# A change to a kernel

A Trainium2 kernel in raw Bass. Each change is traced through the code before it is run; then its result is given, and at the end why.

## The inputs

From the reference program:

~~~python
D_MODEL = 1024
BATCH = 1
SEQ = 256
DEPTH = 1
DEC_BATCH = 8
DEC_SEQ = 1
PAST_LEN = 2048
PAGE_SIZE = 128
CONV_DIM = D_MODEL
CONV_W = 3
HEAD_DIM = 64
N_HEADS = D_MODEL // HEAD_DIM
N_KV = max(N_HEADS // 8, 1)
GROUP = N_HEADS // N_KV
WINDOW = 128
ATTN_BLOCK = 128
ATTN_SCALE = HEAD_DIM ** -0.5
N_BUCKETS = 32
MAX_DISTANCE = 128
NEG_INF = -1e30
N_EXPERTS = 32
TOP_K = 4
D_EXPERT = D_MODEL
SWIGLU_ALPHA = 1.702
SWIGLU_LIMIT = 7.0
MOE_BLOCK = 128
EPS = 1e-5
IN_SPLITS = (CONV_DIM, CONV_DIM, CONV_DIM, N_HEADS * HEAD_DIM, N_KV * HEAD_DIM, N_KV * HEAD_DIM, D_MODEL, D_MODEL)
IN_DIM = sum(IN_SPLITS)
kernel_name = 'hybrid_shortconv_swa_moe_step'
_drawn_inputs = setup_inputs
def setup_inputs(seed: int = 0) -> dict:
    key = jax.random.key(seed)
    ks = jax.random.split(key, 24)
    def nrm(k, shape, s):
        return jax.random.normal(k, shape, jnp.float32) * s
    win_buf = min(WINDOW, PAST_LEN)
    return {
        'x_prompt': nrm(ks[0], (BATCH, SEQ, D_MODEL), 1.0),
        'x_sample': nrm(ks[1], (DEC_BATCH, DEC_SEQ, D_MODEL), 1.0),
        'state_conv': nrm(ks[2], (DEPTH, DEC_BATCH, CONV_W - 1, CONV_DIM), 1.0),
        'cache_k_win': nrm(ks[3], (DEPTH, DEC_BATCH, win_buf, N_KV, HEAD_DIM), 1.0),
        'cache_v_win': nrm(ks[4], (DEPTH, DEC_BATCH, win_buf, N_KV, HEAD_DIM), 1.0),
        'rel_bias': nrm(ks[5], (N_BUCKETS, N_HEADS), 0.5),
        'attn_norm_w': 1.0 + nrm(ks[6], (DEPTH, D_MODEL), 0.01),
        'w_in': nrm(ks[7], (DEPTH, D_MODEL, IN_DIM), D_MODEL ** -0.5),
        'conv_w': nrm(ks[8], (DEPTH, CONV_W, CONV_DIM), CONV_W ** -0.5),
        'q_norm_w': 1.0 + nrm(ks[9], (DEPTH, HEAD_DIM), 0.01),
        'k_norm_w': 1.0 + nrm(ks[10], (DEPTH, HEAD_DIM), 0.01),
        'sinks': nrm(ks[11], (DEPTH, N_HEADS), 0.5),
        'w_out': nrm(ks[12], (DEPTH, D_MODEL, D_MODEL), D_MODEL ** -0.5),
        'ffn_norm_w': 1.0 + nrm(ks[13], (DEPTH, D_MODEL), 0.01),
        'w_router': nrm(ks[14], (DEPTH, D_MODEL, N_EXPERTS), D_MODEL ** -0.5),
        'b_router': nrm(ks[15], (DEPTH, N_EXPERTS), 0.01),
        'w_up': nrm(ks[16], (DEPTH, N_EXPERTS, D_MODEL, 2 * D_EXPERT), D_MODEL ** -0.5),
        'b_up': nrm(ks[17], (DEPTH, N_EXPERTS, 2 * D_EXPERT), 0.01),
        'w_down': nrm(ks[18], (DEPTH, N_EXPERTS, D_EXPERT, D_MODEL), D_EXPERT ** -0.5),
        'b_down': nrm(ks[19], (DEPTH, N_EXPERTS, D_MODEL), 0.01),
    }
def setup_inputs(seed=0):
    import zlib
    import numpy as np
    out = dict(_drawn_inputs(seed))
    spreads = {}
    factors = {'q_norm_w': 8.0,
     'k_norm_w': 4.485,
     'sinks': 41.36,
     'b_up': 8.0,
     'b_down': 8.0,
     'b_router': 2.928}
    for name, (base, spread) in spreads.items():
        noise = np.random.default_rng([zlib.crc32(name.encode()), seed]).standard_normal(out[name].shape)
        drawn = base * np.exp(spread * noise) if base else spread * noise
        out[name] = __import__('jax').numpy.asarray(drawn.astype(out[name].dtype))
    for name, factor in factors.items():
        out[name] = (out[name] * factor).astype(out[name].dtype)
    return out
~~~

## The kernel

This version passes the check below. Parts that the changes do not touch are left out, as marked.

~~~python
from contextlib import ExitStack
import numpy as np
import concourse.bass as bass
from concourse import mybir
from concourse.alu_op_type import AluOpType as ALU
F32 = mybir.dt.float32
BF16 = mybir.dt.bfloat16
I32 = mybir.dt.int32
ACT = mybir.ActivationFunctionType
AX = mybir.AxisListType
D = 1024
SEQ, DEC = 256, 8
NT = SEQ + DEC
KT = D // 128
# ... lines 15 to 20 stand in the diff
EPS = 1e-5
NEG = -1e30
ALPHA, LIMIT = 1.702, 7.0
TOK = [(0, 128), (128, 128), (256, DEC)]
CAP = 64
PASSES = -(-NT // CAP)
PAIRS = NE // 2
# ... lines 28 to 32 left out
UP_CHUNKS, DOWN_CHUNKS = 4, 2
PAIR_CHUNKS = UP_CHUNKS + DOWN_CHUNKS
# ... lines 35 to 41 left out
ODD, EVEN = 0, -PAIR_CHUNKS
# ... lines 43 to 47 left out
def place(c):
    return (c + 3) % SLOTS
# ... lines 50 to 56 stand in the diff
    p = np.arange(128)
    c[:, C_ID:C_ID + 128] = np.eye(128)
    c[:, C_BLK:C_BLK + 128] = (p[:, None] // HD) == (p[None, :] // HD)
    c[:, C_TRI:C_TRI + 128] = p[:, None] < p[None, :]
    c[:, C_ONE:C_ONE + 128] = 1.0
    c[:, C_IOTA:C_IOTA + CAP + 1] = np.arange(CAP + 1)
    rel = np.arange(128)
    exact = NBUCKET // 2
    far = exact + (np.log(np.maximum(rel, 1).astype(np.float32) / np.float32(exact))
                   / np.float32(np.log(MAXDIST / exact)) * np.float32(NBUCKET - exact)).astype(np.int32)
# ... lines 67 to 74 stand in the diff
    groups = [("q", 0), ("q", 1), ("cg", 0), ("xin", 0), ("bg", 0), ("gc", 0),
              ("cg", 1), ("xin", 1), ("bg", 1), ("gc", 1), ("ga", 0), ("ga", 1)]
    for c, (kind, half) in enumerate(groups):
        tiles += [(kind, c + 1, j, 4 * half + j) for j in range(4)]
    return tiles
TILES = tile_list()
CHUNK_COL = {"q": QC, "cg": CG, "xin": XIN, "bg": BG, "gc": GC, "ga": GA}
UNITS = [(0, 0), (1, 0), (1, 4), (0, 4)]
# ... lines 83 to 91 left out
def plan():
    after = {n: [] for n in range(len(TILES))}
# ... lines 94 to 97 left out
    after[3].append(("square_in", 2))
    for j in range(1, 9, 2):
        after[j + 3] += [("squares", j), ("qknorm", j)]
        after[j + 4].append(("qknorm", j + 1))
        for d in (2, 3):
            if j + d < 9:
                after[j + 1 + d].append(("square_in", j + d))
# ... lines 105 to 119 stand in the diff
        after[39 + n].append(("split", n))
    steps = [("anorm", 0), ("s_cols", 0)]
    for n in range(len(TILES)):
        steps.append(("tile", n))
        steps += after[n]
    return steps
STEPS = plan()
V_TURNED, K_TURNED, CACHE_TURNED, CONV_TURNED = 1, 2, 3, 4
TURNS = [(0, 0), (1, 0), (0, 1), (1, 1)]
RAW_TILES = 2
COLS = [(2, 0, 8), (0, 0, 4), (0, 4, 4), (1, 0, 4), (1, 4, 2), (1, 6, 2)]
BRANCH = [("out", (2, 0)), ("out", (0, 0)), ("x_cols", 0), ("rms", 2), ("out", (0, 1)), ("x_cols", 1), ("logits", 2),
          ("s_split", 0), ("out", (1, 0)), ("x_cols", 2), ("rms", 0), ("part", (0, 0, 5)), ("groups", 0), ("x_cols", 3),
# ... lines 133 to 141 stand in the diff
    FILL[_s] = _n
PRE_FILLS = _n
# ... lines 144 to 158 left out
    def __init__(self, sem, base=0):
        self.sem, self.n = sem, base
# ... lines 161 to 163 left out
def build(nc, x_prompt, x_sample, state_conv, cache_k, cache_v, rel_bias, attn_norm_w, w_in, conv_w, q_norm_w,
          k_norm_w, sinks, w_out, ffn_norm_w, w_router, b_router, w_up, b_up, w_down, b_down, consts,
          y_prompt, y_sample, conv_prompt, k_prompt, v_prompt, conv_sample, k_sample, v_sample):
    with ExitStack() as ctx:
        def sb(name, shape, dt=F32):
            return ctx.enter_context(nc.sbuf_tensor(name, shape, dt))
        def sem(name):
            return ctx.enter_context(nc.semaphore(name))
        ring = sb("ring", [128, SLOTS, SLOT])
        x = sb("x", [128, 3, D])
        hn = sb("hn", [128, 3, D])
        cst = sb("cst", [128, C_N])
        rows = sb("rows", [128, 128])
        cols = sb("cols", [128, V_N])
        rb = sb("rb", [NBUCKET, NH])
# ... lines 179 to 192 stand in the diff
        flag = sb("flag", [1, 4], I32)
        AREA = 8 * NT * 4 + KT * (NT + 2) + 2 * NT + 3 * 2048
        area = sb("area", [128, AREA])
# ... lines 196 to 202 left out
        one = Area(0)
        hT = one.take(KT * NT).rearrange("p (k n) -> p k n", k=KT)
        yc = one.take(KT * NT).rearrange("p (k n) -> p k n", k=KT)
        ya = one.take(KT * NT).rearrange("p (k n) -> p k n", k=KT)
# ... lines 207 to 209 left out
        qT = one.take(KT * NT).rearrange("p (k n) -> p k n", k=KT)
        xw = qT
        rstd = tmp[:, 1, :]
        squares = [tmp[:, 0, :], tmp[:, 1, :], rt[:]]
        table = one.take(2048).rearrange("p (h s) -> p h s", h=8)
        prob = one.take(2048).rearrange("p (h s) -> p h s", h=8)
        probT = one.take(2048).rearrange("p (b h q) -> p b h q", b=2, h=8)
        hn_flat = hn[:].rearrange("p m d -> p (m d)")
        k_cache = ya.rearrange("p k n -> p (k n)")[:, 0:1024].rearrange("p (b f) -> p b f", b=DEC)
# ... lines 219 to 224 stand in the diff
        v_blocks = yc[:, 1, 0:SEQ]
        k_last, v_last = yc[:, 2, 0:128], yc[:, 2, 128:256]
        k_new, v_new = yc[:, 3, 0:32], yc[:, 3, 32:64]
        conv_blocks = hn[:, 1, 0:KT * 32]
        sprobT = sb("sprobT", [128, 128])
        stage = [hn[:, 0, :], conv_row[:]]
        xrow = conv_row
# ... lines 232 to 292 left out
        t32 = sb("t32", [128, 3, NE])
        gate = sb("gate", [128, 3, NE])
        rank = sb("rank", [128, NE])
        top8 = sb("top8", [128, 3, 8])
        flag_f32 = sb("flag_f32", [1, 1])
# ... lines 298 to 309 stand in the diff
        consts_loaded = sem("consts_loaded")
        anorm_loaded = sem("anorm_loaded")
# ... lines 312 to 326 left out
        misc_full = sem("misc_full")
        misc_free = sem("misc_free")
# ... lines 329 to 344 left out
        sink_col_loaded = sem("sink_col_loaded")
        sq_ready = sem("sq_ready")
        qk_normed = sem("qk_normed")
# ... lines 348 to 353 stand in the diff
        v_moved = sem("v_moved")
        kv_stored = sem("kv_stored")
        blocks_turned = sem("blocks_turned")
# ... lines 357 to 361 left out
        staging_cleared = sem("staging_cleared")
        prob_moved = sem("prob_moved")
        probT_ready = sem("probT_ready")
        sexp_in = sem("sexp_in")
        sexp_done = sem("sexp_done")
        sprob_ready = sem("sprob_ready")
# ... lines 368 to 442 left out
        def _(sp):
# ... lines 444 to 538 left out
            for b in range(PAIR_CHUNKS):
                turn = PAIR_CHUNKS + b
# ... lines 541 to 556 left out
            for b in range(PAIR_CHUNKS):
                turn = 2 * PAIR_CHUNKS * (PAIRS // 2 - 1) + ODD + b
# ... lines 559 to 589 left out
            for q in (2, 3):
                f = slice(256 * q, 256 * q + 256)
                sp.dma_start(y_sample.rearrange("b t d -> (b t) d")[:, f],
                             sample_out[32 * q:32 * q + DEC, :]).then_inc(final_stored, 16)
# ... lines 594 to 604 left out
        def _(pool):
            pool.wait_ge(cleared, 1)
            for q in range(4):
# ... lines 608 to 614 stand in the diff
                                       [[128, 32], [32 * 128, 4 * DEC], [1, 32]])).then_inc(k_cache_loaded, 16)
            pool.dma_start(w_router_sb, w_router.rearrange("(k p) e -> p k e", p=128)).then_inc(wr_loaded, 16)
            pool.dma_start(brouter[:], bass.AP(b_router.tensor, b_router.offset, [[0, 128], [1, NE]])).then_inc(wr_loaded, 16)
            pool.dma_start(fnorm[:].rearrange("p (q r) -> p q r", r=ROWS),
                           ffn_norm_w.rearrange("(q p r) -> p q r", p=128, r=ROWS)).then_inc(fnorm_loaded, 16)
            pool.wait_ge(rev_stored, 16)
# ... lines 621 to 629 stand in the diff
            pool.dma_start(k_sample[0, :, 0:WIN - 1].rearrange("b s h d -> b (s h d)"),
                           cache_k[:, 1:WIN].rearrange("b s h d -> b (s h d)")).then_inc(stored, 16)
            pool.dma_start(v_sample[0, :, 0:WIN - 1].rearrange("b s h d -> b (s h d)"),
                           cache_v[:, 1:WIN].rearrange("b s h d -> b (s h d)")).then_inc(stored, 16)
            pool.wait_ge(blocks_turned, V_TURNED)
            pool.wait_ge(v_cache_loaded, 16)
            for q in range(4):
                pool.dma_start(v_cache[0:1, :, 32 * q:32 * q + 32], v_new[32 * q + 24:32 * q + 32]).then_inc(vnew_loaded, 16)
# ... lines 638 to 641 left out
            pool.wait_ge(blocks_turned, K_TURNED)
# ... lines 643 to 649 left out
            def move_blocks(u):
                pool.wait_ge(prob_ready, u + 1)
                if u:
                    pool.wait_ge(probT_ready, u)
                for b, qi, kj in moves(u):
                    dst = stage[b][32 * kj:32 * kj + 32].rearrange("p (h a c) -> p h a c", h=8, a=4)[:, :, qi]
                    src = prob[32 * qi:32 * qi + 32, :, 128 * b + 32 * kj:128 * b + 32 * kj + 32]
# ... lines 657 to 674 stand in the diff
                pool.dma_start(conv_prompt[0, 0].rearrange("j (t q r) -> q j t r", q=4, r=32)[q], old).then_inc(stored, 16)
                pool.dma_start(conv_sample[0, :, 1, :].rearrange("b (t q r) -> q b t r", q=4, r=32)[q], new).then_inc(stored, 16)
            pool.wait_ge(misc_free, FILL["values", 3])
            pool.wait_ge(bias_cast, SPLITS)
            for c in range(3):
                rows_ = slice(32 * c, 32 * c + 32)
                for q in range(4):
                    part = slice(32 * q, 32 * q + 32)
                    pool.dma_start(bias_up[rows_, 512 * q:512 * q + 512], up_parts[part, c]).then_inc(bias_moved, 16)
                    pool.dma_start(bias_down[rows_, 256 * q:256 * q + 256], down_parts[c][part]).then_inc(bias_moved, 16)
            pool.wait_ge(stored, 16 * 11)
        @block.scalar
        def _(act):
            act.dma_start(x[:, 1, 0:512], x_prompt[0, 128:256, 0:512]).then_inc(x_loaded[1][0], 16)
            act.dma_start(ident, consts[:, C_ID:C_ID + 128]).then_inc(ident_loaded, 16)
# ... lines 690 to 699 left out
            def raw_columns(h):
                act.wait_ge(x_halves, 2 * h + 2)
                for k in range(4):
                    o = 1024 + 512 * h + 128 * k
                    ins = nc.scalar.activation(xw[:, 4 * h + k, 128:256], pA[:, o:o + 128], ACT.Copy,
                                               scale=cols[:, V_ANORM + 4 * h + k:V_ANORM + 4 * h + k + 1])
                ins.then_inc(raw_act, 1)
            act.wait_ge(misc_free, FILL["anorm", 0])
            raw_columns(0)
            raw_columns(1)
            act.wait_ge(x_loaded[1][1], 16)
# ... lines 711 to 717 stand in the diff
            sigs = 0
            for what, a in STEPS:
                if what == "square_in":
                    act.wait_ge(tile_free_dve, 1 if a == 0 else a + 2)
                    if a >= 3:
                        act.wait_ge(qk_normed, a - 2)
                    src = kT if a == 0 else qT[:, a - 1, :]
                    nc.scalar.activation(squares[a % 3], src, ACT.Square).then_inc(sq_ready, 1)
                elif what == "qknorm":
                    act.wait_ge(misc_free, FILL["squares" if a else "square", a - (a + 1) % 2 if a else 0])
                    nc.scalar.activation(squares[a % 3], squares[a % 3], ACT.Sqrt).then_inc(rt_out, 1)
                elif what == "tile":
# ... lines 730 to 733 left out
                    elif kind in ("gc", "ga"):
# ... lines 735 to 737 left out
                        else:
                            act.wait_ge(qk_normed, 9)
# ... lines 740 to 742 left out
                elif what == "exp":
                    keys = WIN * (UNITS[a][0] + 1)
                    act.wait_ge(prob_biased, a + 1)
                    for h in range(8):
                        nc.scalar.activation(prob[:, h, 0:keys], prob[:, h, 0:keys], ACT.Exp,
                                             bias=stat[:, 16 + h:17 + h], accum_out=stat[:, 24 + h:25 + h])
                    nc.scalar.activation(stat[:, 32:40], stat[:, 32:40], ACT.Exp).then_inc(exp_done, 1)
                elif what == "split":
                    if a == 0:
                        act.wait_ge(bias_loaded, 16 * 8)
                        act.wait_ge(probT_ready, 3)
                    else:
# ... lines 755 to 764 stand in the diff
                    a, half = a
                    r = TOK[a][1]
# ... lines 767 to 770 left out
                    for h in ((0, 1) if a == 2 else (half,)):
# ... lines 772 to 774 left out
                        ins = nc.scalar.activation(hn[0:r, a, f], x[0:r, a, f], ACT.Square,
                                                   accum_out=stat[0:r, 2 * a + h:2 * a + h + 1])
                    if h == 1:
                        ins.then_inc(norm_sq, 1)
                elif what == "half":
# ... lines 780 to 782 left out
                    ins = nc.scalar.activation(hn[:, 1, f], x[:, 1, f], ACT.Square, accum_out=stat[:, 3 + a:4 + a])
# ... lines 784 to 793 left out
            for n, a in enumerate((2, 0, 1)):
                r = TOK[a][1]
                act.wait_ge(ex_in, n + 1)
                nc.scalar.activation(gate[0:r, a, :], lg[0:r, a, :], ACT.Exp,
                                     bias=stat[0:r, 52 + a:53 + a]).then_inc(ex_out, 1)
# ... lines 799 to 802 left out
            def hn_split(n):
                m, h = HN_HALVES[n]
                src = hn[:, m, 512 * h:512 * h + 512]
# ... lines 806 to 876 left out
        def _(dve):
            V = nc.vector
            step = Count(dve_step)
            def link(ins):
                ins.then_inc(dve_step, 1)
                dve.wait_ge(dve_step, step.next())
            misc = Count(misc_full)
            def misc_bank():
                n = misc.next()
                dve.wait_ge(misc_full, n)
                return pM[:, (n - 1) % 2, :]
# ... lines 888 to 895 left out
            def columns(n):
                m, k0, nk = COLS[n]
                t0, r = TOK[m]
                src = misc_bank()[:, 0:nk * r].rearrange("p (k n) -> p k n", k=nk)
# ... lines 900 to 910 left out
            for what, a in STEPS:
# ... lines 912 to 914 left out
                elif what == "s_cols":
                    weighted(0, KT, SEQ, DEC, misc_bank()[:, 0:KT * DEC]).then_inc(misc_free, 1)
# ... lines 917 to 919 left out
                    ins = squared(1)
# ... lines 921 to 924 left out
                    link(V.tensor_tensor(stat[:, 8:11], stat[:, 0:3], stat[:, 3:6], ALU.add))
                    V.tensor_scalar(stat[:, 8:11], stat[:, 8:11], 1.0 / D, EPS, ALU.mult, ALU.add).then_inc(norm_in, 1)
                    dve.wait_ge(norm_rt, 1)
                    V.reciprocal(stat[:, 12:15], stat[:, 8:11]).then_inc(norm_inv, 1)
                elif what == "vectors":
                    V.tensor_copy(cols[:, V_FNORM:], misc_bank()[:, V_FNORM:V_N]).then_inc(misc_free, 1)
                    dve.wait_ge(misc_free, FILL["vectors", 0])
# ... lines 932 to 938 stand in the diff
                    if a == 0:
                        V.tensor_copy(rstd, misc_bank()[:, 0:NT]).then_inc(misc_free, 1)
                        dve.wait_ge(misc_free, FILL["rstd", 0])
                    if kind in ("k", "q", "v"):
                        dve.wait_ge(tile_full, a + 1)
                        dst = {"k": kT, "v": vT, "q": qT[:, t, :]}[kind]
                        if a < RAW_TILES:
                            V.tensor_tensor(dst, src, rstd, ALU.mult).then_inc(tile_free_dve, 1)
                        else:
                            V.tensor_copy(dst, src).then_inc(tile_free_dve, 1)
# ... lines 949 to 991 left out
                elif what == "squares":
                    V.tensor_scalar(squares[a % 3], misc_bank()[:, 0:NT], 1.0 / HD, EPS, ALU.mult,
                                    ALU.add).then_inc(misc_free, 1)
                    b = misc_bank()
                    for h in range(2):
                        ins = V.tensor_scalar(squares[(a + 1) % 3][HD * h:HD * h + HD], b[HD - HD * h:2 * HD - HD * h, 0:NT],
                                              1.0 / HD, EPS, ALU.mult, ALU.add)
                    ins.then_inc(misc_free, 1)
                elif what == "qknorm":
                    rt_ = squares[a % 3]
                    dve.wait_ge(rt_out, a + 1)
                    link(V.reciprocal(rt_, rt_))
                    dst, w = (kT, V_KN) if a == 0 else (qT[:, a - 1, :], V_QN)
                    ins = V.scalar_tensor_tensor(out=dst, in0=dst, scalar=cols[:, w:w + 1], in1=rt_,
                                                 op0=ALU.mult, op1=ALU.mult)
                    if a == 0:
                        link(ins)
                        ins = V.tensor_copy(kR[:], kT[:, 0:SEQ][:, ::-1])
                    ins.then_inc(qk_normed, 1)
                elif what == "v_rows":
                    V.transpose(v_blocks, vR)
                    V.transpose(v_last, vT[:, 128:256])
                    V.transpose(v_new, vT[:, NT - 32:NT]).then_inc(blocks_turned, 1)
                elif what == "k_rows":
                    dve.wait_ge(qk_normed, 1)
                    V.transpose(k_last, kT[:, 128:256])
                    V.transpose(k_new, kT[:, NT - 32:NT]).then_inc(blocks_turned, 1)
                elif what == "state_cols":
                    dve.wait_ge(state_loaded, 16 * 4)
# ... lines 1021 to 1031 stand in the diff
                    link(V.transpose(k_cacheT.rearrange("p b s -> p (b s)"), k_cache.rearrange("p b f -> p (b f)")))
                    V.tensor_copy(k_cacheT[:, :, 0], kT[:, SEQ:NT]).then_inc(blocks_turned, 1)
                elif what == "bias":
                    q, t0 = UNITS[a]
                    keys = WIN * (q + 1)
# ... lines 1037 to 1040 left out
                    for kv in range(NKV):
                        ins = V.scalar_tensor_tensor(
# ... lines 1043 to 1047 left out
                elif what == "peak":
                    q, t0 = UNITS[a]
                    keys = WIN * (q + 1)
# ... lines 1051 to 1059 left out
                elif what == "norm":
                    keys = WIN * (UNITS[a][0] + 1)
# ... lines 1062 to 1064 left out
                    for h in range(8):
                        ins = V.tensor_scalar(prob[:, h, 0:keys], prob[:, h, 0:keys], stat[:, 40 + h:41 + h], None,
                                              ALU.mult)
                    ins.then_inc(prob_ready, 1)
                elif what == "turn":
                    dve.wait_ge(prob_moved, MOVED[a])
                    for b in range(UNITS[a][0] + 1):
                        ins = V.transpose(probT[:, b].rearrange("p h q -> p (h q)"), stage[b])
                    ins.then_inc(probT_ready, 1)
                elif what == "values":
                    q, t0 = UNITS[a]
                    b = misc_bank()
                    dst = ya[:].rearrange("p (kv j) n -> p kv j n", kv=NKV)
# ... lines 1078 to 1106 stand in the diff
                    V.tensor_tensor(raw_down, raw_down, down_parts[a], ALU.subtract).then_inc(bias_left, 1)
                elif what == "conv_rows":
                    V.transpose(conv_blocks.rearrange("p (t r) -> p t r", r=32),
                                cx[:, :, SEQ - 22:SEQ + 2 + DEC]).then_inc(blocks_turned, 1)
            V.tensor_copy(count_w.rearrange("p a n -> p (a n)"), cst[:, C_TRI:C_TRI + 256])
            dve.wait_ge(wr_loaded, 32)
            for k in range(KT):
                ins = V.tensor_scalar(w_router_sb[:, k, :], w_router_sb[:, k, :],
                                      cols[:, V_FNORM + k:V_FNORM + k + 1], None, ALU.mult)
            ins.then_inc(wr_ready, 1)
            def select(i):
                return V.tensor_copy(sel[0:96], cst[0:96, C_SEL:C_SEL + NE + 2][:, bass.ds(i * 2, 2)].unsqueeze(2)
                                     .to_broadcast([96, 2, CAP])).then_inc(sel_ready, 1)
# ... lines 1120 to 1124 left out
            for what, a in BRANCH:
                if what == "out":
                    a, half = a
                    r = TOK[a][1]
                    for h in ((0, 1) if a == 2 else (half,)):
# ... lines 1130 to 1139 left out
                        for j in range(4):
                            ins = V.tensor_tensor(xs, pB[32 * j:32 * j + DEC, h, :], xs, ALU.add)
# ... lines 1142 to 1180 left out
                elif what == "count":
# ... lines 1182 to 1188 left out
                    if a == 0:
# ... lines 1190 to 1192 left out
                        for j in range(3):
                            ins = V.tensor_scalar(s_pos[32 * j:32 * j + DEC, 0:NE], t32[0:DEC, 2, :], -1.0, None, ALU.add)
# ... lines 1195 to 1266 left out
                def link(ins):
                    nonlocal n
                    n += 1
                    ins.then_inc(dve_step, 1)
                    dve.wait_ge(dve_step, LINKS * g + (step0 + n))
# ... lines 1272 to 1422 left out
        def _(pe):
            fills = Count(misc_full)
            def misc_bank():
                if fills.n >= 2:
                    pe.wait_ge(misc_free, fills.n - 1)
                return pM[:, (fills.next() - 1) % 2, :]
            def matmul(out, w, m, start=True, stop=True):
                return pe.matmul(out, w, m, start=start, stop=stop, skip_group_check=True)
            def tr(out, src):
                return pe.transpose(out, src, ident[0:src.shape[0], 0:src.shape[0]])
# ... lines 1433 to 1445 left out
            for what, a in STEPS:
# ... lines 1447 to 1511 left out
                elif what == "square":
# ... lines 1513 to 1516 left out
                    matmul(b[:, 0:NT], cst[:, C_BLK:C_BLK + 128], squares[0]).then_inc(misc_full, 1)
                elif what == "squares":
                    b = [misc_bank(), misc_bank()]
                    pe.wait_ge(sq_ready, a + 2)
                    for h in range(2):
                        s = slice(HD * h, HD * h + HD)
                        for i in range(2):
                            c = HD * (h ^ i)
# ... lines 1525 to 1537 stand in the diff
                    pe.wait_ge(qk_normed, 9 if t0 else 5)
                    if a:
                        pe.wait_ge(prob_biased, a)
                    for t in range(4):
                        for kv in range(NKV):
                            s = slice(HD * kv, HD * kv + HD)
# ... lines 1544 to 1547 left out
                elif what == "values":
# ... lines 1549 to 1552 left out
                    for kv in range(NKV):
                        for b in range(q + 1):
                            for odd in range(2):
                                mm = matmul(o[HD * odd:HD * odd + HD, 256 * kv:256 * kv + 256],
                                            v_row[:, b + 1 - q, HD * kv:HD * kv + HD],
                                            probT[:, b, 4 * kv + odd:4 * kv + 4:2, :],
# ... lines 1559 to 1593 stand in the diff
            def out_part(a, n, k0, k1):
                w = ring[:, place(W_IN_CHUNKS + n), :].rearrange("p (k n) -> p k n", k=KT)
# ... lines 1596 to 2052 left out
def kernel(**inputs):
# ... lines 2054 to 2061 left out
        args.append(ap[0] if name in _BY_LAYER else ap)
    arrays["in_consts"] = constants()
    args.append(nc.dram_tensor("in_consts", (128, C_N), F32, kind="ExternalInput").ap())
    for n, shape in enumerate(_OUTS):
        args.append(nc.dram_tensor(f"out_{n}", shape, F32, kind="ExternalOutput").ap())
# ... lines 2067 to 2069 left out
~~~

## The check

Each version is built for the chip and then run in the instruction-level simulator with its race detector on. The run must end, and the outputs must be finite and agree with the reference within bounds. A version can fail by a data race, a semaphore race, a deadlock, NaN or inf, wrong values, a read of memory that it has not written, or a refusal by the build. The simulator fills memory that was never written with NaN and refuses most reads of bytes that still belong to an earlier tile. The race detector takes semaphore waits and drains, with what follows from them, as order. Queue order serves between TensorE's matmuls and transposes, except in the row-tile case below; on another engine it does not order a compute instruction's write after an earlier compute instruction's read, whatever the distance. It also counts as data races, when nothing orders them, two engines on one PSUM bank and 32-partition quadrant, reads included; two matmuls from different row tiles of one tiling mode into one bank and quadrant; and two Pool instructions in which different Q7 cores both read or both write the same 16 partitions, the cores being counted from each operand's start partition. A wait on an engine's compute instruction covers its earlier compute instructions. Most reads of SBUF or PSUM bytes last written under another tensor's name are refused, padding included.

## Change 1, to the kernel above

~~~diff
--- before.py
+++ after.py
@@ -15,6 +15,7 @@
 HD, NKV, GROUP = 64, 2, 8
 NH = NKV * GROUP
 WIN = 128
+REV = 4 * WIN + 1
 NBUCKET, MAXDIST = 32, 128
 NE, TOPK = 32, 4
 FF = 1024
@@ -50,7 +51,7 @@
 def filled(c):
     return sum(32 * (n > 0) for n in range(c + 1) if n % SLOTS == c % SLOTS)
 XIN, BG, CG, QC, KC_, VC_, GC, GA = 0, 1024, 2048, 3072, 4096, 4224, 4352, 5376
-C_ID, C_IOTA, C_SEL, C_BLK, C_TRI, C_ONE, C_BUCKET, C_HEAD, C_N = 0, 128, 193, 227, 355, 483, 611, 739, 867
+C_ID, C_IOTA, C_SEL, C_BLK, C_TRI, C_ONE, C_BUCKET, C_N = 0, 128, 193, 227, 355, 483, 611, 739
 V_ANORM, V_FNORM, V_CONV, V_QN, V_KN, V_N = 0, 8, 16, 40, 41, 42
 def constants():
     c = np.zeros((128, C_N), np.float32)
@@ -67,8 +68,6 @@
     bucket = np.where(rel < exact, rel, np.minimum(far, NBUCKET - 1))
     c[0:NBUCKET, C_BUCKET:C_BUCKET + 128] = bucket[None, :] == np.arange(NBUCKET)[:, None]
     c[:, C_SEL:C_SEL + NE + 2] = (p[:, None] % NE) == np.arange(NE + 2)[None, :] % NE
-    head = (p // 64) * GROUP + p % GROUP
-    c[0:NH, C_HEAD:C_HEAD + 128] = head[None, :] == np.arange(NH)[:, None]
     return c
 def tile_list():
     tiles = [("k", 0, 0, 0), ("v", 0, 1, 0)]
@@ -105,15 +104,14 @@
     after[3].append(("v_rows", 0))
     after[5].append(("k_rows", 0))
     after[5].append(("state_cols", 0))
-    after[7].append(("sample_table", 0))
     after[7].append(("cache_cols", 0))
     for n in range(len(TILES)):
         for what in ("turn", "scores", "bias", "peak", "exp", "norm", "values"):
             for u, at in enumerate(UNIT_STEPS):
                 if at[("scores", "bias", "peak", "exp", "norm", "turn", "values").index(what)] == n:
                     after[n].append((what, u))
-    for n, what, part in ((15, "s_scores", 0), (16, "s_bias", 0), (18, "s_norm", 0),
-                          (21, "s_turn", 0), (24, "s_values", 0), (31, "s_values", 1)):
+    for n, what, part in ((15, "s_scores", 0), (16, "s_exp", 0), (18, "s_norm", 0),
+                          (21, "s_turn", 0), (24, "s_values", 0)):
         after[n].append((what, part))
     after[36].append(("conv_rows", 0))
     for n in range(SPLITS):
@@ -133,9 +131,9 @@
           ("logits", 0), ("part", (0, 5, KT)), ("half", 0), ("part", (1, 0, 3)), ("count", 0), ("part", (1, 3, 6)),
           ("x_cols", 4), ("part", (1, 6, KT)), ("half", 1), ("ahead", 1), ("x_cols", 5), ("rms", 1), ("logits", 1),
           ("gather", 1), ("count", 1), ("gather", 2)]
-FILLS_OF = {"half": 0, "tile": 0, "square_in": 0, "split": 0, "qknorm": 0, "scores": 0, "bias": 0, "exp": 0, "norm": 0, "turn": 0, "peak": 0, "s_norm": 0, "out": 0, "rms": 0,
+FILLS_OF = {"half": 0, "tile": 0, "square_in": 0, "split": 0, "qknorm": 0, "scores": 0, "bias": 0, "exp": 0, "norm": 0, "turn": 0, "peak": 0, "s_norm": 0, "s_exp": 0, "out": 0, "rms": 0,
             "v_rows": 0, "k_rows": 0, "state_cols": 0, "cache_cols": 0, "conv_rows": 0,
-            "s_split": 0, "part": 0, "ahead": 0, "gather": 0, "s_scores": 2, "squares": 2}
+            "s_split": 0, "part": 0, "ahead": 0, "gather": 0, "squares": 2}
 FILL, _n = {}, 0
 for _s in STEPS + BRANCH + [("x_turn", n) for n in range(4)]:
     _n += FILLS_OF.get(_s[0], 1)
@@ -179,14 +177,11 @@
         brouter = sb("brouter", [128, NE])
         fnorm = sb("fnorm", [128, KT])
         sink = sb("sink", [128, NKV, GROUP])
-        sink_col = sb("sink_col", [NH, 1])
-        ssink = sb("ssink", [128, 1])
         conv_row = sb("conv_row", [128, D])
         state_c = sb("state_c", [128, KT, DEC, 2])
         keys = sb("keys", [128, 1024])
         v_row = keys[:, 0:384].rearrange("p (m f) -> p m f", m=3)
         kR = keys[:, 640:896]
-        sprob = keys[:, 896:1024]
         tmp = sb("tmp", [128, 2, NT])
         rt = sb("rt", [128, NT])
         stat = sb("stat", [128, 64])
@@ -219,6 +214,9 @@
         v_cache = hn_flat[:, 1024:2048].rearrange("p (b f) -> p b f", b=DEC)
         k_cacheT = hn_flat[:, 2048:3072].rearrange("p (b s) -> p b s", b=DEC)
         stab = sb("stab", [128, WIN])
+        s_table = conv_row[:, 512:512 + NKV * (WIN + 1)].rearrange("p (kv s) -> p kv s", kv=NKV)
+        s_prob = hn[:, 2, 0:512].rearrange("p (kv m s) -> p kv m s", kv=NKV, m=2)
+        s_probT = hn[:, 2, 512:1024].rearrange("p (kv m r) -> p kv m r", kv=NKV, m=2)
         state_rows = conv_row[:, 0:KT * 32]
         state_blocks = conv_row[:, KT * 32:2 * KT * 32]
         vR = yc[:, 0, 0:SEQ]
@@ -298,12 +296,14 @@
         zeros = table.rearrange("p h s -> p (h s)")[:, 0:256].bitcast(BF16)
         rev_sb = prob.rearrange("p h s -> p (h s)")[0:NH, 0:3 * WIN]
         rev_down = prob.rearrange("p h s -> p (h s)")[0:NH, 3 * WIN:4 * WIN]
+        rev_sink = prob.rearrange("p h s -> p (h s)")[0:NH, 4 * WIN:REV]
+        rev_all = prob.rearrange("p h s -> p (h s)")[0:NH, 0:REV]
         ident = cst[:, C_ID:C_ID + 128]
         pA = ctx.enter_context(nc.psum_tensor("pA", [128, 2048], F32))
         pB = ctx.enter_context(nc.psum_tensor("pB", [128, 2, 512], F32))
         pM = ctx.enter_context(nc.psum_tensor("pM", [128, 2, 512], F32))
         early_sig = pM[:, (PRE_FILLS + 1) % 2, :]
-        rev_dram = nc.dram_tensor("rev_scratch", (NH, 3 * WIN), F32, kind="Internal")
+        rev_dram = nc.dram_tensor("rev_scratch", (NH, REV), F32, kind="Internal")
         x_loaded = [[sem(f"x_loaded{m}{h}") for h in range(2)] for m in range(2)]
         x_sample_loaded = sem("x_sample_loaded")
         ident_loaded = sem("ident_loaded")
@@ -348,6 +348,7 @@
         rt_out = sem("rt_out")
         rev_stored = sem("rev_stored")
         table_loaded = sem("table_loaded")
+        s_table_loaded = sem("s_table_loaded")
         k_cache_loaded = sem("k_cache_loaded")
         v_cache_loaded = sem("v_cache_loaded")
         vnew_loaded = sem("vnew_loaded")
@@ -608,7 +609,8 @@
                 pool.dma_start(state_rows[32 * q:32 * q + 2 * DEC].rearrange("p (t r) -> p t r", r=32),
                                state_conv.rearrange("b j (t q r) -> q (b j) t r", q=4, r=32)[q]).then_inc(state_loaded, 16)
             pool.wait_ge(misc_free, FILL["bias_table", 0])
-            pool.dma_start(rev_dram[:, :], rev_sb).then_inc(rev_stored, 16)
+            pool.wait_ge(sink_col_loaded, 16)
+            pool.dma_start(rev_dram[:, :], rev_all).then_inc(rev_stored, 16)
             for q in range(4):
                 pool.dma_start(k_cache[32 * q:32 * q + 32].rearrange("p b (a r) -> p (b a) r", r=32),
                                bass.AP(cache_k.tensor, cache_k.offset + 32 * q,
@@ -621,9 +623,13 @@
             def load_table(t0):
                 for kv in range(NKV):
                     h0 = kv * GROUP + t0
-                    src = bass.AP(rev_dram, h0 * 3 * WIN, [[1, 128], [3 * WIN, 4], [1, 2 * WIN]])
+                    src = bass.AP(rev_dram, h0 * REV, [[1, 128], [REV, 4], [1, 2 * WIN]])
                     pool.dma_start(table[:, 4 * kv:4 * kv + 4, :], src).then_inc(table_loaded, 16)
             load_table(0)
+            for kv in range(NKV):
+                for g in range(4):
+                    src = bass.AP(rev_dram, kv * GROUP * REV + 3 * WIN, [[REV, GROUP], [0, 4], [1, WIN + 1]])
+                    pool.dma_start(s_table[32 * g:32 * g + 32, kv, :], src).then_inc(s_table_loaded, 16)
             pool.wait_ge(norm_in, 1)
             pool.dma_start(v_cache, cache_v.rearrange("b s h d -> s b (h d)")).then_inc(v_cache_loaded, 16)
             pool.dma_start(conv_sample[0, :, 0, :], state_conv[:, 1, :]).then_inc(stored, 16)
@@ -657,18 +663,20 @@
                     pool.dma_start(dst, src).then_inc(prob_moved, 16)
             pool.wait_ge(norm_in, 1)
             nc.gpsimd.memset(stage[0], 0.0).then_inc(staging_cleared, 1)
-            pool.wait_ge(blocks_turned, CACHE_TURNED)
+            pool.wait_ge(staging_cleared, 1)
+            move_blocks(0)
+            pool.wait_ge(sexp_in, 1)
             nc.gpsimd.memset(stage[1], 0.0).then_inc(staging_cleared, 1)
             pool.wait_ge(staging_cleared, 2)
-            move_blocks(0)
             pool.wait_ge(prob_biased, 2)
             load_table(4)
-            pool.wait_ge(misc_free, FILL["s_scores", 0])
+            move_blocks(1)
+            pool.wait_ge(misc_free, FILL["s_values", 0])
             for q in range(4):
                 pool.dma_start(raw_up[32 * q:32 * q + 32], b_up[:, 512 * q:512 * q + 512]).then_inc(bias_loaded, 16)
                 pool.dma_start(raw_down[32 * q:32 * q + 32], b_down[:, 256 * q:256 * q + 256]).then_inc(bias_loaded, 16)
-            for u in (1, 2, 3):
-                move_blocks(u)
+            move_blocks(2)
+            move_blocks(3)
             pool.wait_ge(blocks_turned, CONV_TURNED)
             for q in range(4):
                 old, new = (conv_blocks[32 * q + a:32 * q + b].rearrange("p (t r) -> p t r", r=32) for a, b in ((22, 24), (24, 32)))
@@ -711,7 +719,7 @@
             nc.scalar.activation(hn[:, 1, 512:D], x[:, 1, 512:D], ACT.Square, accum_out=stat[:, 4:5]).then_inc(norm_sq, 1)
             act.wait_ge(norm_in, 1)
             nc.scalar.activation(stat[:, 8:11], stat[:, 8:11], ACT.Sqrt).then_inc(norm_rt, 1)
-            act.dma_start(sink_col[:], sinks.rearrange("(h a) -> h a", a=1)).then_inc(sink_col_loaded, 16)
+            act.dma_start(rev_sink, sinks.rearrange("(h a) -> h a", a=1)).then_inc(sink_col_loaded, 16)
             for kv in range(NKV):
                 act.dma_start(sink[:, kv, :],
                               bass.AP(sinks.tensor, sinks.offset + kv * GROUP, [[0, 128], [1, GROUP]])).then_inc(sink_loaded, 16)
@@ -755,10 +763,12 @@
                         act.wait_ge(bias_left, a)
                     nc.scalar.activation(up_parts[:, a], raw_up, ACT.Copy)
                     nc.scalar.activation(down_parts[a], raw_down, ACT.Copy).then_inc(bias_cast, 1)
-                elif what == "s_bias":
+                elif what == "s_exp":
                     act.wait_ge(sexp_in, 1)
-                    nc.scalar.activation(sprob[:], sprob[:], ACT.Exp, bias=stat[:, 48:49], accum_out=stat[:, 49:50])
-                    nc.scalar.activation(stat[:, 50:51], stat[:, 50:51], ACT.Exp).then_inc(sexp_done, 1)
+                    for r in range(4):
+                        row = s_prob[:, r // 2, r % 2]
+                        nc.scalar.activation(row, row, ACT.Exp, bias=stat[:, 48 + r:49 + r], accum_out=stat[:, 52 + r:53 + r])
+                    nc.scalar.activation(stat[:, 56:60], stat[:, 56:60], ACT.Exp).then_inc(sexp_done, 1)
             halves = norms = 0
             for what, a in BRANCH:
                 if what == "out":
@@ -932,7 +942,8 @@
                 elif what == "bias_table":
                     b = misc_bank()
                     link(V.tensor_copy(rev_sb[:, WIN - 1:2 * WIN - 1], b[0:NH, 0:128]))
-                    V.tensor_copy(rev_down, rev_sb[:, 2 * WIN - 2:WIN - 2:-1]).then_inc(misc_free, 1)
+                    V.tensor_copy(rev_down[:, 0:1], rev_sb[:, WIN - 1:WIN])
+                    V.tensor_copy(rev_down[:, 1:WIN], rev_sb[:, 2 * WIN - 2:WIN - 1:-1]).then_inc(misc_free, 1)
                 elif what == "tile":
                     kind, _, _, t = TILES[a]
                     src = pB[:, a % 2, 0:NT]
@@ -1021,11 +1032,6 @@
                     link(V.transpose(state_blocks, state_rows))
                     V.tensor_copy(state_c[:].rearrange("p k b j -> p k (b j)"),
                                   state_blocks.rearrange("p (k s) -> p k s", k=KT)[:, :, 0:2 * DEC])
-                elif what == "sample_table":
-                    b = misc_bank()
-                    V.tensor_copy(stab[:, 1:WIN], b[:, 0:WIN - 1])
-                    V.tensor_copy(stab[:, 0:1], b[:, WIN - 1:WIN])
-                    V.tensor_copy(ssink[:], b[:, 128:129]).then_inc(misc_free, 1)
                 elif what == "cache_cols":
                     dve.wait_ge(k_cache_loaded, 16 * 4)
                     dve.wait_ge(qk_normed, 1)
@@ -1078,29 +1084,37 @@
                     V.tensor_copy(dst[:, :, t0 // 2:t0 // 2 + 2, 128 * q:128 * q + 128],
                                   b.rearrange("p (kv j n) -> p kv j n", kv=NKV, j=2)).then_inc(misc_free, 1)
                 elif what == "s_scores":
+                    b = misc_bank()
+                    dve.wait_ge(s_table_loaded, 16 * 8)
+                    scores_ = b.rearrange("p (kv m s) -> p kv m s", kv=NKV, m=2)
                     for kv in range(NKV):
-                        V.tensor_copy(sprobT[:, 64 * kv:64 * kv + 64], misc_bank()[:, 0:64]).then_inc(misc_free, 1)
-                elif what == "s_bias":
-                    b = misc_bank()
-                    dve.wait_ge(misc_free, FILL["sample_table", 0])
-                    V.scalar_tensor_tensor(out=sprob[:], in0=b[:, 0:128], scalar=HD ** -0.5, in1=stab[:],
-                                           op0=ALU.mult, op1=ALU.add).then_inc(misc_free, 1)
+                        ins = V.scalar_tensor_tensor(out=s_prob[:, kv], in0=scores_[:, kv], scalar=HD ** -0.5,
+                                                     in1=s_table[:, kv, 0:WIN].unsqueeze(1).to_broadcast([128, 2, WIN]),
+                                                     op0=ALU.mult, op1=ALU.add)
+                    ins.then_inc(misc_free, 1)
                     dve.wait_ge(misc_free, misc.n)
-                    link(V.tensor_reduce(stat[:, 48:49], sprob[:], AX.X, ALU.max))
-                    link(V.tensor_tensor(stat[:, 48:49], stat[:, 48:49], ssink[:], ALU.max))
-                    link(V.tensor_scalar(stat[:, 48:49], stat[:, 48:49], -1.0, None, ALU.mult))
-                    V.tensor_tensor(stat[:, 50:51], stat[:, 48:49], ssink[:], ALU.add).then_inc(sexp_in, 1)
+                    m = stat[:, 48:52].rearrange("p (kv m) -> p kv m", kv=NKV)
+                    sinks_ = s_table[:, :, WIN:WIN + 1].to_broadcast([128, NKV, 2])
+                    link(V.tensor_reduce(stat[:, 48:52], s_prob.rearrange("p kv m s -> p (kv m) s"), AX.X, ALU.max))
+                    link(V.tensor_tensor(m, m, sinks_, ALU.max))
+                    link(V.tensor_scalar(stat[:, 48:52], stat[:, 48:52], -1.0, None, ALU.mult))
+                    V.tensor_tensor(stat[:, 56:60].rearrange("p (kv m) -> p kv m", kv=NKV), m, sinks_, ALU.add).then_inc(sexp_in, 1)
                 elif what == "s_norm":
                     dve.wait_ge(sexp_done, 1)
-                    link(V.tensor_tensor(stat[:, 49:50], stat[:, 49:50], stat[:, 50:51], ALU.add))
-                    link(V.reciprocal(stat[:, 51:52], stat[:, 49:50]))
-                    V.tensor_scalar(sprob[:], sprob[:], stat[:, 51:52], None, ALU.mult).then_inc(sprob_ready, 1)
+                    link(V.tensor_tensor(stat[:, 52:56], stat[:, 52:56], stat[:, 56:60], ALU.add))
+                    link(V.reciprocal(stat[:, 52:56], stat[:, 52:56]))
+                    rows_ = s_prob.rearrange("p kv m s -> p (kv m) s")
+                    V.tensor_tensor(rows_, rows_, stat[:, 52:56].unsqueeze(2).to_broadcast([128, 4, WIN]),
+                                    ALU.mult).then_inc(sprob_ready, 1)
                 elif what == "s_turn":
-                    V.tensor_copy(sprobT[:], misc_bank()[:, 0:128]).then_inc(misc_free, 1)
+                    V.tensor_copy(s_probT.rearrange("p kv m r -> p (kv m r)"), misc_bank()).then_inc(misc_free, 1)
                 elif what == "s_values":
                     b = misc_bank()
-                    V.tensor_copy(ya[:, :, SEQ + 4 * a:SEQ + 4 * a + 4].rearrange("p t b -> p b t"),
-                                  b[:, 0:32].rearrange("p (b t) -> p b t", b=4)).then_inc(misc_free, 1)
+                    for kv in range(NKV):
+                        src = b[HD * kv:HD * kv + HD, 0:64].rearrange("p (n j o) -> p o j n", j=4, o=2)
+                        for odd in range(2):
+                            ins = V.tensor_copy(ya[HD * odd:HD * odd + HD, 4 * kv:4 * kv + 4, SEQ:], src[:, odd])
+                    ins.then_inc(misc_free, 1)
                 elif what == "split" and a < SPLITS - 1:
                     dve.wait_ge(bias_cast, a + 1)
                     V.tensor_tensor(raw_up, raw_up, up_parts[:, a], ALU.subtract)
@@ -1525,13 +1539,6 @@
                             mm = matmul(b[i][c:c + HD, 0:NT], cst[s, C_ONE:C_ONE + HD], squares[(a + i) % 3][s])
                             if h:
                                 mm.then_inc(misc_full, 1)
-                elif what == "sample_table":
-                    b = misc_bank()
-                    pe.wait_ge(misc_free, FILL["bias_table", 0])
-                    pe.wait_ge(sink_col_loaded, 16)
-                    heads = cst[0:NH, C_HEAD:C_HEAD + 128]
-                    matmul(b[:, 0:128], heads, rev_down)
-                    matmul(b[:, 128:129], heads, sink_col[:]).then_inc(misc_full, 1)
                 elif what == "scores":
                     q, t0 = UNITS[a]
                     keys = WIN * (q + 1)
@@ -1559,35 +1566,33 @@
                                             start=(b == 0), stop=(b == q))
                     mm.then_inc(misc_full, 1)
                 elif what == "s_scores":
-                    banks = [misc_bank() for kv in range(NKV)]
+                    b = misc_bank()
                     pe.wait_ge(qk_normed, 9)
                     pe.wait_ge(blocks_turned, CACHE_TURNED)
-                    for n in range(DEC):
-                        for kv in range(NKV):
-                            s = slice(HD * kv, HD * kv + HD)
-                            mm = matmul(banks[kv][:, 8 * n:8 * n + 8], k_cacheT[s, n, :], qT[s, :, SEQ + n])
-                            if n == DEC - 1:
-                                mm.then_inc(misc_full, 1)
-                elif what == "s_bias":
-                    b = misc_bank()
-                    pe.wait_ge(misc_free, fills.n - 1)
-                    tr(b[:, 0:128], sprobT[:]).then_inc(misc_full, 1)
+                    for m in range(2):
+                        for g in range(4):
+                            for kv in range(NKV):
+                                s = slice(HD * kv, HD * kv + HD)
+                                o = WIN * (2 * kv + m)
+                                n = SEQ + 4 * m
+                                mm = matmul(b[32 * g:32 * g + 32, o:o + WIN], qT[s, :, n:n + 4], k_cacheT[s, 4 * m + g, :])
+                    mm.then_inc(misc_full, 1)
                 elif what == "s_turn":
                     b = misc_bank()
                     pe.wait_ge(sprob_ready, 1)
-                    tr(b[:, 0:128], sprob[:]).then_inc(misc_full, 1)
+                    for r in range(4):
+                        mm = tr(b[:, 128 * r:128 * r + 128], s_prob[:, r // 2, r % 2])
+                    mm.then_inc(misc_full, 1)
                 elif what == "s_values":
                     b = misc_bank()
                     pe.wait_ge(misc_free, fills.n - 1)
                     pe.wait_ge(v_cache_loaded, 16)
                     pe.wait_ge(vnew_loaded, 16 * 4)
-                    for n in range(4 * a, 4 * a + 4):
+                    for n in range(DEC):
+                        g = n % 4
                         for kv in range(NKV):
-                            for odd in range(2):
-                                o = 64 * kv + 8 * n
-                                c = 8 * (n % 4) + 4 * kv
-                                mm = matmul(b[HD * odd:HD * odd + HD, c:c + 4],
-                                            v_cache[:, n, HD * kv:HD * kv + HD], sprobT[:, o + odd:o + 8:2])
+                            mm = matmul(b[HD * kv:HD * kv + HD, 8 * n:8 * n + 8], v_cache[:, n, HD * kv:HD * kv + HD],
+                                        s_probT[:, kv, n // 4, 33 * g:32 * g + 32:4])
                     mm.then_inc(misc_full, 1)
             pe.wait_ge(probT_ready, len(UNITS))
             pe.wait_ge(tile_free_act, ACT_TILES[len(TILES)])
~~~

### Trace

1. Hunks in diff order.
- Constants: `REV = 513`; `C_HEAD` dropped, `C_N` becomes 739.
- Plan: `sample_table`, `s_bias` and `("s_values", 1)` leave; `s_exp` enters at 16.
- `FILLS_OF`: `s_exp` 0; `s_scores` falls from 2 to the default 1.
- Buffers: `sink_col`, `ssink`, `sprob` go; `s_table` (conv_row 512..769), `s_prob` (hn[:,2,0:512]), `s_probT` (hn[:,2,512:1024]) come.
- `rev_sink`, `rev_all`, wider `rev_dram`; semaphore `s_table_loaded`.
- Pool: waits `sink_col_loaded`, stores `rev_all`, eight `s_table` DMAs, reordered clears and block moves.
- ACT: sink DMA goes to `rev_sink`; `s_exp` makes five activations on `s_prob` and stat 48..59.
- DVE: `rev_down` in two copies; new `s_scores`, `s_norm`, `s_turn`, `s_values`.
- PE: `sample_table` gone; `s_scores` into one pM bank with 32-row outputs; four transposes; `s_values` in one fill.

2. Reversed table. Does rotating `rev_down` keep the key order? The old `stab[0]` took `rev_down[127]`, which is rev_sb[127], and `stab[i]` took rev_sb[255-i]. The new first copy writes rev_sb[127] at 0. The slice `2 * WIN - 2:WIN - 1:-1` runs 254 down to 128, 127 elements, filling 1..127 with rev_sb[255-i]. The values are equal. The linked first copy precedes both reads, and `misc_free` on the second copy covers the first. Values close.

3. Store and reload. `rev_all` spans columns 0..512: table 0..383, `rev_down` 384..511, sink 512. Pool waits for `FILL["bias_table", 0]` and `sink_col_loaded` 16, so both writers are covered before the store; `rev_stored` precedes the loads. The initial fill of `rev_sb` is left out. For an `s_table` load the source is `[[REV, 8], [0, 4], [1, 129]]`, so row 4t+j of each 32-row group holds head 8*kv+t, with the sink in column 128. DVE waits for 16 * 8, the total of eight loads. The source repeats elements, which the Trainium skill's DMA page permits for a source; the destination names each element once.

4. Fill counts. Old sample fills: 1 + 2 + 1 + 1 + 2 = 7. New: 1 + 1 + 1 = 3. The difference of 4 is even, so the bank `early_sig` picks with `(PRE_FILLS + 1) % 2` keeps its parity. PE and DVE each take one bank per `s_scores`, `s_turn`, `s_values`. Counts agree.

5. Overlap of `s_prob` with `k_cacheT`. The latter is hn_flat 2048..3071, which is exactly hn[:,2]. Does DVE write `s_prob` while PE still reads keys? DVE calls `misc_bank()`, which waits for the increment of the last score matmul; that covers PE's earlier reads. `s_probT` is written after `s_turn` has filled its bank, later still. Both are views of `hn`, so no name changes. Closed by `mm.then_inc(misc_full, 1)`.

6. Staging. stage[1] is all of conv_row, including `s_table` and the state areas. Its memset now waits for `sexp_in` 1, set by the last DVE reader of `s_table`; the state reads on DVE come earlier in the same queue. Unit 0 is (0, 0), and its turn uses `range(1)`, so only stage[0] is needed, cleared under `staging_cleared` 1. The bias loads wait for `FILL["s_values", 0]`; whether `turn` 2 comes early enough to make a cycle depends on `UNIT_STEPS`, which is left out. No verdict rests there.

7. PE `s_scores`. One bank: `b = misc_bank()` is `pM[:, i, :]`, 512 fp32, one 2 KiB bank. Trips:
- m=0, g=0, kv=0: s = 0:64, output b[0:32, 0:128], weights qT[0:64, :, 256:260], K=64, M=32.
- m=0, g=0, kv=1: s = 64:128, output b[0:32, 256:384], weights from partitions 64..127.
- m=0, g=2, kv=0 and kv=1: b[64:96, 0:128] and b[64:96, 256:384].
- m=1, g=3, kv=0 and kv=1: b[96:128, 128:256] and b[96:128, 384:512].
The columns are right: o = 128 * (2kv + m) matches `"p (kv m s)"`, and row 32g + 4t + g pairs token 4m+g with its own keys.

8. Do the two kv matmuls collide? Per the Trainium skill's TensorE page, the row part of the tile position comes from where the stationary and moving operands start in SBUF: here 0 and 64, both with 64 rows and 32 output columns. These are two row tiles of one tiling mode. Both write the same bank and the same quadrant g. The PSUM page states that such a pair raises a collision, disjoint columns notwithstanding, and that software must order them. Is there an order? Between the kv=0 and kv=1 instructions there is no wait; the loop has a single increment, after its end. The check excludes row tiles from TensorE queue order. The waits on `qk_normed` and `blocks_turned` come before the whole loop. Nothing orders the pair.

9. Was the removed form different? It had `banks = [misc_bank() for kv in range(NKV)]`: each kv half, hence each row tile, wrote its own bank. The `squares` block sends the halves to `b[i][c:c + HD]` with c = HD * (h ^ i), so adjacent matmuls of different rows use different quadrants. The new loop loses that separation on every one of its eight (m, g) pairs.

10. Softmax. `tensor_reduce` gives [128, 4] in order kv, m; sinks broadcast to [128, 2, 2]; each in-place step is linked. ACT's bias columns 48..51 and sums 52..55 match r = 2kv + m. Off-diagonal rows use real tokens' scores and stay finite. `sexp_done` on the last activation covers the rest. This closes.

11. PE `s_turn` and `s_values`. The transposes are full 128-row operations into four column ranges. `33 * g:32 * g + 32:4` for g=3 gives 99..127, eight columns; g=0 gives 0..28, eight. The value matmuls have K=128, one row tile, with kv in column halves, so there is no row-tile conflict. The DVE copy reads column 8n + 2j + o into ya tile 4kv + j, half o, which is right.

12. Weighing. The arithmetic, reload, fill parity and reuse of hn hold; the Pool order rests on unseen steps and is only a possible fault. The row-tile collision in `s_scores` is present on every schedule, from the first kv pair. The forecast is a data race: a PSUM bank and quadrant written by two unordered row tiles.

Verdict before the run: it fails with a data race (chance of passing: 4 in 100).

### Result

The version was refused by the build.

~~~text
AssertionError: matmul: the stationary operand (lhsT) lowers to [[17248, 64], [264, 8], [1, 4]], which must be a [K, M] pattern with exactly one free dimension (got 3 dims including the partition dim); slice or rearrange lhsT so its free dims merge (the compiler back end: "RHS AP can only have one free dimension")
  line 2072, in kernel: build(nc, *args)
  line 1436, in build: @block.tensor
  line 1578, in _: mm = matmul(b[32 * g:32 * g + 32, o:o + WIN], qT[s, :, n:n + 4], k_cacheT[s, 4 * m + g, :])
  line 1444, in matmul: return pe.matmul(out, w, m, start=start, stop=stop, skip_group_check=True)
~~~

## Trying a fix

The build stops at the first `s_scores` matmul. Its stationary operand `qT[s, :, n:n + 4]` lowers to 64 partitions, then 8 tiles at step 264 and 4 tokens at step 1. As 4 * 1 is not 264, the free dims cannot merge, and a stationary operand may have one. The change set this off by taking four tokens at once; the old line moved `qT[s, :, SEQ + n]`. A repair can supply 32 adjacent query columns in the order 4t + j. The same loop also has the slip of steps 7 to 9: kv halves from partitions 0 and 64 share one bank and quadrant. Packing each half with zeros in the other 64 partitions gives both matmuls all 128 rows, so one place mends both and the fill count stays. Every printed use of `sprobT` is gone, and its 128 columns fit exactly.

~~~diff
--- before.py
+++ after.py
@@ -1085,4 +1085,12 @@
                                   b.rearrange("p (kv j n) -> p kv j n", kv=NKV, j=2)).then_inc(misc_free, 1)
                 elif what == "s_scores":
+                    dve.wait_ge(qk_normed, 9)
+                    for kv in range(NKV):
+                        s = slice(HD * kv, HD * kv + HD)
+                        z = slice(HD * (1 - kv), HD * (1 - kv) + HD)
+                        V.memset(sprobT[z, 64 * kv:64 * kv + 64], 0.0)
+                        ins = V.tensor_copy(sprobT[s, 64 * kv:64 * kv + 64].rearrange("p (m t j) -> p t m j", m=2, j=4),
+                                            qT[s, :, SEQ:NT].rearrange("p t (m j) -> p t m j", m=2))
+                    ins.then_inc(qk_normed, 1)
                     b = misc_bank()
                     dve.wait_ge(s_table_loaded, 16 * 8)
@@ -1568,13 +1576,12 @@
                 elif what == "s_scores":
                     b = misc_bank()
-                    pe.wait_ge(qk_normed, 9)
+                    pe.wait_ge(qk_normed, 10)
                     pe.wait_ge(blocks_turned, CACHE_TURNED)
                     for m in range(2):
                         for g in range(4):
                             for kv in range(NKV):
-                                s = slice(HD * kv, HD * kv + HD)
                                 o = WIN * (2 * kv + m)
-                                n = SEQ + 4 * m
-                                mm = matmul(b[32 * g:32 * g + 32, o:o + WIN], qT[s, :, n:n + 4], k_cacheT[s, 4 * m + g, :])
+                                c = 32 * (2 * kv + m)
+                                mm = matmul(b[32 * g:32 * g + 32, o:o + WIN], sprobT[:, c:c + 32], k_cacheT[:, 4 * m + g, :])
                     mm.then_inc(misc_full, 1)
                 elif what == "s_turn":
~~~

The stationary slice is now one run of 32 columns, and the zero rows add nothing to the sums while removing the row-tile pair. The tenth increment of `qk_normed` follows DVE's wait for nine and orders PE after the packing. The four packing writes are disjoint. What remains open is a left-out use of `sprobT` and the Pool order, which rests on the unseen `UNIT_STEPS` and could still deadlock; passing is somewhat more likely than not. Chance of passing: 66 in 100.

The patched version passed the check.

The run confirms that the packed operand builds and that the patched version meets the bounds; it was not run on a chip. The patch cures the fault. It gives up the two 64-row tiles: half of each stationary operand is zeros, and PE also waits for the packing on DVE. A bank per `kv`, as before the change, would keep the row tiles apart, but by itself it would leave the refused operand as it is. No run tested the zero rows alone, so the race they prevent was never shown.

## Why change 1 failed

The deciding rule, one free dimension for lhsT, comes from the message. The kernel before the change kept it with `k_cacheT[s, n, :]`, one contiguous run, on the stationary side; the single-token query slice was on the moving side. The change swapped the two operands and widened the query slice.

On a chip. The build refuses this version, so no program exists and nothing reaches a chip.

The trace in hindsight. Step 7 went wrong. It recorded "weights qT[0:64, :, 256:260], K=64, M=32", counting 8 × 4 = 32 columns as if any slice with 32 elements could be loaded as weights. Partition ranges and the product were checked, not the steps, although the `rearrange` of `qT` and NT = 264 are printed.

Step 12 then ranked a race first, although a build refusal comes before any run.

Step 8 found a second fault, row tiles 0 and 64 writing one bank and quadrant, which the check's stated rule counts as a race. The build stopped first, so no run showed it. The patched version does not have it: all its `s_scores` matmuls span 128 rows. Step 9's reason for `squares` is inexact: the adjacent matmuls h = 0, i = 1 and h = 1, i = 0 both use c = 64, and are kept apart by bank, not quadrant.

To carry over. When a change makes a slice the stationary operand of a matmul, write out its [step, count] pairs and check that the free dimensions merge into one, as this build requires; counting columns is not enough.
